# A change to a kernel

A Trainium2 kernel in raw Bass. Each change is traced through the code before it is run; then its result is given, and at the end why.

## The inputs

From the reference program:

~~~python
D_MODEL = 1024
BATCH = 1
SEQ = 256
DEPTH = 2
N_EVEN = (DEPTH + 1) // 2
N_ODD = DEPTH // 2
CONV_WIDTH = 4
NORM_EPS = 1e-6
LRU_WIDTH = D_MODEL
LRU_BLOCKS = 16
LRU_BLOCK = LRU_WIDTH // LRU_BLOCKS
LRU_C = 8.0
SSD_WIDTH = D_MODEL
SSD_HEAD_DIM = 64
SSD_HEADS = SSD_WIDTH // SSD_HEAD_DIM
SSD_GROUPS = 2
SSD_STATE = 128
SSD_CHUNK = 128
SSD_CONV_CH = SSD_WIDTH + 2 * SSD_GROUPS * SSD_STATE
REC_IN = 2 * LRU_WIDTH + SSD_WIDTH + SSD_CONV_CH + SSD_HEADS
REC_OUT = LRU_WIDTH + SSD_WIDTH
ATT_HEADS = 16
ATT_HEAD_DIM = D_MODEL // ATT_HEADS
ATT_WIDTH = ATT_HEADS * ATT_HEAD_DIM
ROPE_DIM = ATT_HEAD_DIM // 4
ROPE_THETA = 500000.0
DILATED_PATTERNS = ((128, 1), (512, 4), (2048, 16))
FFN_HIDDEN = -(-8 * D_MODEL // (3 * 256)) * 256
CHUNK = 64
Q_BLOCK = 128
MLA_HEADS = 8
MLA_Q_LORA = 512
MLA_KV_LORA = 256
MLA_NOPE = 128
MLA_ROPE = 64
MLA_V = 128
MLA_WIDTH = MLA_HEADS * MLA_V
ROPE_BASE = 10000.0
RWKV_HEAD = 64
RWKV_HEADS = D_MODEL // RWKV_HEAD
GLA_HEADS = 4
def setup_inputs(seed=0):
    out = dict(first_inputs(seed))
    for name, value in second_inputs(seed + 1).items():
        if name != "x":
            out[name + "_2"] = value
    return out
def setup_inputs(seed=0):
    import zlib
    import numpy as np
    out = dict(_drawn_inputs(seed))
    spreads = {}
    factors = {'lru_b_r': 8.0,
     'lru_b_i': 8.0,
     'att_norm': 3.026,
     'att_q_norm': 5.515,
     'att_k_norm': 5.918,
     'norm_post_2': 3.047,
     'rwkv_k_a_2': 4.559,
     'rwkv_r_k_2': 4.173}
    for name, (base, spread) in spreads.items():
        noise = np.random.default_rng([zlib.crc32(name.encode()), seed]).standard_normal(out[name].shape)
        drawn = base * np.exp(spread * noise) if base else spread * noise
        out[name] = jnp.asarray(drawn.astype(out[name].dtype))
    for name, factor in factors.items():
        out[name] = (out[name] * factor).astype(out[name].dtype)
    return out
~~~

## The kernel

This version passes the check below. Parts that the changes do not touch are left out, as marked.

~~~python
from contextlib import ExitStack
import numpy as np
import concourse.bass as bass
from concourse import mybir
F32 = mybir.dt.float32
F32R = mybir.dt.float32r
I32 = mybir.dt.int32
ALU = mybir.AluOpType
ACT = mybir.ActivationFunctionType
AX = mybir.AxisListType.X
P = 128
T = 256
TT = T // P
D = 1024
DK = D // P
COLS = 256
EPS = 1e-6
GN_EPS = 64e-5
FFN = 2816
# ... lines 20 to 75 left out
    at, n = {}, 0
    for name, a in parts.items():
        at[name] = (n, n + a.shape[1])
# ... lines 79 to 90 left out
    at, pack, row = {}, 0, 0
# ... lines 92 to 94 left out
        at[name] = (pack, row, n)
# ... lines 96 to 101 left out
IN_AT = {}
# ... lines 103 to 107 left out
    def __init__(self, sem):
        self.sem, self.counts = sem, {}
    def due(self, eng, n=1):
        k = self.counts[id(eng)] = self.counts.get(id(eng), 0) + n
        return k
class Banks:
    def __init__(self, tiles, full, free):
        self.banks, self.filled, self.emptied = list(zip(tiles, full, free)), 0, 0
    def fill(self):
        tile, full, free = self.banks[self.filled % len(self.banks)]
        self.filled += 1
        return tile, free, full.sem
    def empty(self):
        self.emptied += 1
        return self.banks[(self.emptied - 1) % len(self.banks)]
def program(nc, A, out, stop=None):
    with ExitStack() as ctx:
        def sem(name):
            return Count(ctx.enter_context(nc.semaphore(name)))
# ... lines 127 to 129 left out
        COMMON = CONST.shape[1] + PACKS * P + 2 * DK * T + 6 * T + 4 + 56
        common = ctx.enter_context(nc.sbuf_tensor("common", [P, COMMON], F32))
        with nc.sbuf_tensor("arena", [P, AR - COMMON], F32) as arena:
            pass
        KD_ = FFN // P
        UNIT, RAWS, HIGHS = DK * P, 5, 3
        WHOLE = 2 * KD_ * COLS + 2 * 2 * T
        SPLIT_AT, SPLIT = COMMON + WHOLE, 2 * 2 * DK * COLS + 2 * DK * T + 2 * KD_ * T
        psum = [ctx.enter_context(nc.psum_tensor(f"bank{i}", [P, 512], F32))[:, :] for i in range(8)]
# ... lines 139 to 157 left out
        def rounded(*shape, at=None):
# ... lines 159 to 164 left out
            with ExitStack() as room:
                if at > COMMON:
                    room.enter_context(nc.sbuf_tensor(f"below_{views_made[0]}", [P, at - COMMON], F32))
                v = room.enter_context(nc.sbuf_tensor(f"rounded_{views_made[0]}", [P, n], F32R))
            return shaped(v[:, :], shape)
        def apart(at, *shape):
            n = int(np.prod(shape))
            views_made[0] += 1
            with ExitStack() as room:
                room.enter_context(nc.sbuf_tensor(f"below_{views_made[0]}", [P, at - COMMON], F32))
                v = room.enter_context(nc.sbuf_tensor(f"apart_{views_made[0]}", [P, n], F32))
            return shaped(v[:, :], shape)
# ... lines 177 to 182 left out
        ident, ones, ones64, half, tri = (const(n) for n in ("ident", "ones", "ones64", "half", "tri"))
        cols = buf(PACKS * P)
        def col(name, i=0, n=1):
            name, _, l = name.partition("/")
# ... lines 187 to 189 left out
        X = buf(DK, T)
        H = buf(DK, T)
        STAT = buf(4, T)
        biases = buf(4)
# ... lines 194 to 198 left out
        with nc.sbuf_tensor("whole", [P, WHOLE], F32) as whole, nc.sbuf_tensor("parts", [P, SPLIT], F32R) as parts:
# ... lines 200 to 219 left out
        LAST, SUMS, RSTD = buf(16), buf(TT), buf(TT)
# ... lines 221 to 223 left out
        XTOK = spare[:, 0:TT * D].rearrange("p (a b) -> p a b", a=TT)
        XDTE = spare[:, TT * D:TT * D + D]
        BTOK = spare[:, 3 * D:3 * D + 2 * P].rearrange("p (a b) -> p a b", a=2)
# ... lines 227 to 241 stand in the diff
        place[0] = first_base
        Q, K, SQA, RS = (buf(DK, T) for _ in range(4))
        assert place[0] == SPLIT_AT + 4 * slot_floats
# ... lines 245 to 248 left out
        MX, SM = [buf(TT) for _ in range(2)], [buf(TT) for _ in range(4)]
        place[0] = AR - 2 * 3 * D - (PACKS - FIRST_PACKS) * P
        at_modulation = place[0]
        ADA_W, ADA_SUM, PACK2 = buf(2, 3 * D // 2), buf(2, 3 * D // 2), buf(PACKS - FIRST_PACKS, P)
        OUT_HIGHS = [rounded(UNIT, at=at_modulation + 3 * D + 15 + n * UNIT) for n in range(HIGHS)]
        place[0] = at_modulation
# ... lines 255 to 261 stand in the diff
        UNIT_RAW, UNIT_LOW = zip(*[in_place(UNIT) for _ in range(RAWS)])
        assert place[0] == base + WHOLE
# ... lines 264 to 321 left out
        SQT, _, RST = (buf(DK, T) for _ in range(3))
# ... lines 323 to 336 left out
        IU, BQ = ([x.rearrange("p x (k e) c -> p k e x c", e=2) for x in pair] for pair in (INV_UB, KV_UV))
        ZR = BDF
# ... lines 339 to 346 stand in the diff
        unit_used = sem("unit_used")
        layer_high, layer_split, layer_high_again = sem("layer_input_high"), sem("layer_input_split"), sem("layer_input_high_again")
        layer_raw, bonus_sums = sem("layer_input_raw"), sem("bonus_sums")
        vector_step, scalar_step = sem("vector_step_done"), sem("scalar_step_done")
        vbanks = Banks(psum[2:5], [sem(f"full_for_vector_{i}") for i in range(3)],
                       [sem(f"vector_emptied_{i}") for i in range(3)])
        abanks = Banks(psum[5:8], [sem(f"full_for_scalar_{i}") for i in range(3)],
# ... lines 354 to 386 left out
        hidden_ready = sem("hidden_ready")
# ... lines 388 to 419 left out
        rms_ready = sem("rms_ready")
# ... lines 421 to 426 left out
        act_squares = sem("act_squares")
# ... lines 428 to 437 left out
        scaled = sem("scaled")
# ... lines 439 to 445 stand in the diff
        ada_added = [sem("modulation_weights_added_a"), sem("modulation_weights_added_b")]
# ... lines 447 to 450 left out
        pe, dve, act, gp, sp = nc.tensor, nc.vector, nc.scalar, nc.gpsimd, nc.sync
        block = ctx.enter_context(nc.Block())
        def along(c, a, b):
# ... lines 454 to 496 stand in the diff
                self.by_token, self.high, self.per, self.highs = by_token, high, per, highs or UNIT_HIGH
            def through(self, more=0):
                return self.first + self.units - 1 + more
# ... lines 500 to 510 left out
        def load_units(job):
            for i in range(job.units):
                u = job.first + i
                if u >= RAWS:
                    sp.wait_ge(unit_used.sem, u - RAWS + 1)
                for to, frm in job.loads(i, UNIT_RAW[u % RAWS].rearrange("p (k c) -> p k c", k=job.kt)):
                    sp.dma_start(to, frm).then_inc(unit_landed[u % RAWS].sem, 16)
                if u == RAWS - 1:
                    load_rows_and_constants()
        def multiply_units(job, units=None, pieces=None, after=None):
# ... lines 521 to 545 left out
        def multiply_unit(job, i):
# ... lines 547 to 557 left out
            if job.by_token:
                pieces = x[0].shape[1] // job.kt
                at = i % pieces * job.kt
                for n in range(job.width // COLS):
# ... lines 562 to 565 left out
                    for t in range(TT):
                        for k in range(job.kt):
                            for a, b in passes:
                                begins = (at + k, a, b) == (0, 0, 0) and (t == 0 or pieces == 1)
                                ends = at + k == x[0].shape[1] - 1 and (a, b) == passes[-1]
# ... lines 571 to 602 left out
        def take_units(eng, job, step, before=None, only=None):
            for i in range(job.n) if only is None else only:
# ... lines 605 to 608 left out
                step(i, psum[s].rearrange("p (a b) -> p a b", a=2), taken[s].sem, (job.at + i) // 2)
# ... lines 610 to 619 left out
        def two(dst, i, lo=0, n=T):
            if isinstance(i, int):
                return dst[:, 2 * i:2 * i + 2, lo:lo + n]
            return dst[:, bass.ds(i * 2, 2), lo:lo + n]
# ... lines 624 to 627 left out
        def keep(dst, func, lo=0):
            return lambda i, bank, done, rounds: act.activation(two(dst, i, lo), bank, func).then_inc(done, 1)
        def keep_tokens(dst):
            return lambda i, bank, done, rounds: act.activation(tokens(dst, i), bank, ACT.Copy).then_inc(done, 1)
        def add_to_x(i, bank, done, rounds):
            dve.tensor_tensor(two(X, i), bank, two(X, i), ALU.add).then_inc(done, 1)
        def sums_pe(sq, nt, groups=1, ready=squares_ready):
            for g in range(groups):
                bank, free, done = abanks.fill()
                pe.wait_ge(free.sem, free.due(pe))
                for k in range(nt):
                    if k % 2 == 0:
# ... lines 640 to 645 stand in the diff
            return pe.matmul(bank[:, 0:T], ones, sq[:, k + 1, :], start=False, stop=k + 2 == nt)
        def logarithms_act():
            act.preload_act_table_set("natural_log_exp_and_others")
        def rms_act(n, groups=1, row=0, through=None):
            for g in range(row, row + groups):
                bank, full, free = abanks.empty()
                act.wait_ge(full.sem, full.due(act))
                act.activation(STAT[:, g, :], bank[:, 0:T], ACT.Ln, bias=biases[:, 0:1], scale=1.0 / n)\
                   .then_inc(free.sem, 1)
                act.wait_ge(free.sem, free.due(act))
            if through is not None:
                high_act(through)
            act.activation(STAT[:, row:row + groups, :], STAT[:, row:row + groups, :], ACT.Exp, scale=-0.5)\
               .then_inc(rms_ready.sem, 1)
            act.wait_ge(rms_ready.sem, rms_ready.due(act))
# ... lines 661 to 665 left out
        def gained_high_act(k, gain):
            act.activation(H_PARTS[0][:, k, :], X[:, k, :], ACT.Copy, scale=gain(k))\
               .then_inc(first_high.sem, 1)
        def gained_low_v(ks, gain):
            for k in ks:
                dve.wait_ge(first_high.sem, first_high.due(dve))
                dve.scalar_tensor_tensor(H_PARTS[1][:, k, :], X[:, k, :], gain(k), H_PARTS[0][:, k, :].bitcast(F32), ALU.mult, ALU.subtract)\
                   .then_inc(first_split.sem, 1)
        def square_pair_act(i):
            act.activation(two(H, i), two(X, i), ACT.Square)\
               .then_inc(act_squares.sem, 1)
        def stage_parts_act(job, gain, next_highs=None):
# ... lines 678 to 690 left out
        att_gain = lambda k: col("att_norm", k)
# ... lines 692 to 701 left out
        def head_sums_pe(sq, nt, banks, wait=True):
# ... lines 703 to 756 left out
        def unit_columns(w, lo, c=P, k=0):
# ... lines 758 to 762 left out
        def first_proj(w, n, lo, high, rhs=HX):
# ... lines 764 to 769 left out
        rec_oa = Stream(4, 8, MIX[:, 0:DK], unit_columns(A["rec_w_out"][0], 0))
        rec_ob = Stream(4, 8, (DIRECT_HIGH, DIRECT_LOW), unit_columns(A["rec_w_out"][0], 0, P, DK), high="scalar", highs=OUT_HIGHS)
# ... lines 772 to 787 stand in the diff
            w = A["w_in_2"][l]
# ... lines 789 to 798 left out
            def kr_loads(i, slot):
                frm = wv[:, :, IN_AT["kr"]:IN_AT["kr"] + 64]
                return [(slot[:, :, 0:64], frm), (slot[:, :, 64:128], frm)]
            def gv_loads(i, slot):
                lo = IN_AT["gv"] + i // 2 * COLS
# ... lines 804 to 808 left out
            return {
# ... lines 810 to 826 left out
                "go": merge("gla_w_o_2", (OG_HIGH, OG_LOW), "scalar"),
# ... lines 828 to 838 stand in the diff
            at += j.n
# ... lines 840 to 876 left out
        def attend_v(heads, scale, mask, sc, mx, sm, take):
            for i in range(heads + 4):
# ... lines 879 to 889 left out
                if 1 <= i <= heads:
                    dve.wait_ge(probs_ready.sem, probs_ready.due(dve))
                    sums = sm[(i - 1) % 3]
# ... lines 893 to 1078 left out
        def ssd_decays_pe(t, groups):
# ... lines 1080 to 1084 left out
            for h in groups:
                bank, free, done = vbanks.fill()
                pe.wait_ge(free.sem, free.due(pe))
                pe.matmul(bank, ones, flat(ADTRI[:, h:h + 4, :]), start=True, stop=True).then_inc(done, 1)
# ... lines 1089 to 1104 left out
        def ssd_out_pe(t):
            pe.wait_ge(ssd_operand.sem, ssd_operand.due(pe))
            for h in range(0, 16, 4):
                bank, free, done = vbanks.fill()
                pe.wait_ge(free.sem, free.due(pe))
                for n in range(4):
                    e = (h + n) // 2
                    o = bank[:, n * P:n * P + P]
                    last = pe.matmul(o, XTOK[:, t, e * P:e * P + P], SEG[:, h + n, :], start=True, stop=t == 0)
                    if t:
# ... lines 1115 to 1128 stand in the diff
            multiply_units(rec_xb0, pieces=(first_split, 2))
# ... lines 1130 to 1158 left out
            sums_pe(UU[:, 0:4], 4, ready=act_squares)
# ... lines 1160 to 1208 stand in the diff
            bank, free, done = abanks.fill()
            pe.wait_ge(free.sem, free.due(pe))
            sums = flat(ADA_SUM)
# ... lines 1212 to 1214 left out
        def turn_heads_pe(x):
            pe.wait_ge(head_normed.sem, head_normed.due(pe))
            for k in range(0, DK, 2):
                bank, free, done = vbanks.fill()
# ... lines 1219 to 1228 stand in the diff
            modulation_pe(0)
# ... lines 1230 to 1291 left out
        def fill_both(banks):
            pair = [banks.fill() for _ in range(2)]
# ... lines 1294 to 1669 left out
        def rec_v():
# ... lines 1671 to 1735 left out
            dve.wait_ge(rms_ready.sem, rms_ready.due(dve))
# ... lines 1737 to 1745 left out
            take_units(dve, rec_oa, add_to_x, only=range(3, 4))
# ... lines 1747 to 1753 stand in the diff
        def direct_norm_v(k):
# ... lines 1755 to 1761 left out
        def modulate_one_v(l, k, s):
            dve.wait_ge(ada_landed[s].sem, 16 * (l * DK + k + 1))
            if k == 0:
                if s == 0:
                    dve.wait_ge(condition_ready.sem, 1)
                    if l:
                        dve.wait_ge(modulation_summed.sem, l)
                dve.tensor_scalar(ADA_SUM[:, s, :], ADA_W[:, s, :], CA[:, 0:1], None, ALU.mult)\
                   .then_inc(ada_added[s].sem, 1)
            else:
                dve.wait_ge(ada_added[s].sem, l * DK + k)
                dve.scalar_tensor_tensor(ADA_SUM[:, s, :], ADA_W[:, s, :], CA[:, k:k + 1], ADA_SUM[:, s, :],
                    ALU.mult, ALU.add)\
                   .then_inc(ada_added[s].sem, 1)
# ... lines 1776 to 1862 left out
        def ssd_out_v(t):
            here = slice(t * P, t * P + P)
            for k in range(0, DK, 2):
# ... lines 1866 to 1874 left out
                if t:
# ... lines 1876 to 2003 stand in the diff
            dve.wait_ge(head_squares.sem, head_squares.due(dve))
        def scaled_halves_v(job, dst, more, only):
            def step(i, bank, done, rounds):
                dve.tensor_tensor(two(dst, i), bank, over(STAT[:, 0, :], 2, T), ALU.mult).then_inc(done, 1)
# ... lines 2008 to 2030 left out
        def attention_v():
            dve.wait_ge(later_constants.sem, later_constants.due(dve, 16))
            split_v(att_q.first + 3)
            dve.wait_ge(rms_ready.sem, rms_ready.due(dve))
# ... lines 2035 to 2048 left out
            split_v(att_v[1].through())
            rotate_v(K)
# ... lines 2051 to 2057 stand in the diff
            dve.tensor_scalar(k, src, 0.15915494309189535, magic, ALU.mult, ALU.add)\
               .then_inc(vector_step.sem, 1)
# ... lines 2060 to 2098 left out
        def merge_v(job, tmp, more, after=None):
            def step(i, bank, done, rounds):
# ... lines 2101 to 2104 left out
                dve.tensor_tensor(two(M, i), two(M, i), tile, ALU.add).then_inc(merged.sem, 1)
# ... lines 2106 to 2109 left out
        def mla_v(j, l):
# ... lines 2111 to 2119 left out
            more = 5
# ... lines 2121 to 2695 left out
        def rec_act():
# ... lines 2697 to 2792 left out
            for k in range(0, DK, 2):
                act.wait_ge(gated.sem, gated.due(act))
                act.activation(UU[:, k:k + 2, :], XD[:, k:k + 2, :], ACT.Square)\
                   .then_inc(act_squares.sem, 1)
# ... lines 2797 to 2800 left out
            for k in range(0, DK, 2):
                act.wait_ge(direct_normed.sem, direct_normed.due(act, 2))
# ... lines 2803 to 2811 stand in the diff
            act.wait_ge(full.sem, full.due(act))
# ... lines 2813 to 2828 left out
        def head_tokens_act(part, only):
            def step(i, bank, done, rounds):
# ... lines 2831 to 2834 left out
        def att_act():
# ... lines 2836 to 2856 left out
            head_tokens_act(1, range(1))
# ... lines 2858 to 2864 stand in the diff
        def mla_act(j, l):
# ... lines 2866 to 2892 left out
        def rwkv_act(j, l):
            n2 = lambda n: f"{n}_2/{l}"
            act.wait_ge(lora_zeroed.sem, lora_zeroed.due(act))
            act.dma_start(flat(W2)[0:64, 0:D], A["rwkv_w2_2"][l]).then_inc(lora_weights.sem, 16)
            act.dma_start(flat(W2)[64:128, D:2 * D], A["rwkv_a2_2"][l]).then_inc(lora_weights.sem, 16)
# ... lines 2898 to 3157 left out
~~~

## The check

Each version is built for the chip and then run in the instruction-level simulator with its race detector on. The run must end, and the outputs must be finite and agree with the reference within bounds. A version can fail by a data race, a semaphore race, a deadlock, NaN or inf, wrong values, a read of memory that it has not written, or a refusal by the build. The simulator fills memory that was never written with NaN and refuses most reads of bytes that still belong to an earlier tile.

## Change 1, to the kernel above

~~~diff
--- before.py
+++ after.py
@@ -227,15 +227,17 @@
         CBM = spare[:, 3 * D + 2 * P:3 * D + 4 * P].rearrange("p (a b) -> p a b", a=2)
         PREV = spare[:, 3 * D + 4 * P:4 * D + 4 * P].rearrange("p (a b) -> p a b", a=2)
         place[0] = first_base
-        WHOLE_AT, WHOLE_N = UNIT + UNIT // 2, KD_ * P
-        WHOLE_UP, WHOLE_DOWN = ([whole[:, WHOLE_AT + n * WHOLE_N:WHOLE_AT + n * WHOLE_N + k * c].rearrange("p (k c) -> p k c", k=k) for n in range(2)]
-                                for k, c in ((DK, COLS), (KD_, P)))
-        silu_g, hidden = (apart(SPLIT_AT + SPLIT + n * 2 * T, 2, T) for n in range(2))
+        slot_floats = DK * COLS
+        WHOLE_AT = HIGHS * UNIT
+        WHOLE_SLOTS = [whole[:, WHOLE_AT + n * slot_floats:WHOLE_AT + (n + 1) * slot_floats] for n in range(2)]
+        WHOLE_UP = [x.rearrange("p (k g c) -> p k g c", k=DK // 2, g=2) for x in WHOLE_SLOTS]
+        WHOLE_DOWN = [x.rearrange("p (k c) -> p k c", k=2) for x in WHOLE_SLOTS]
+        DOWN_TOK = WHOLE_SLOTS[1].rearrange("p (t d) -> p t d", t=TT)
+        silu_g, hidden = (apart(SPLIT_AT + SPLIT + n * 2 * T, TT, COLS) for n in range(2))
         assert SPLIT_AT + SPLIT + 4 * T <= AR - 2 * 3 * D - (PACKS - FIRST_PACKS) * P
-        slot_floats = DK * COLS
         part_slots = [[parts[:, (2 * s + e) * slot_floats:(2 * s + e + 1) * slot_floats] for e in range(2)] for s in range(2)]
-        UP_W = [[x.rearrange("p (k c) -> p k c", k=DK) for x in pair] for pair in part_slots]
-        DOWN_W = [[x[:, 0:KD_ // 2 * P].rearrange("p (k c) -> p k c", c=P) for x in pair] for pair in part_slots]
+        UP_W = [[x.rearrange("p (k c) -> p k c", k=DK // 2) for x in pair] for pair in part_slots]
+        DOWN_W = [[x.rearrange("p (k c) -> p k c", k=2) for x in pair] for pair in part_slots]
         H_PARTS = [parts[:, (4 + e) * slot_floats:(5 + e) * slot_floats].rearrange("p (k t) -> p k t", t=T) for e in range(2)]
         hidden_at = 6 * slot_floats
         HIDDEN_PARTS = [parts[:, hidden_at + e * KD_ * T:hidden_at + (e + 1) * KD_ * T].rearrange("p (k t) -> p k t", t=T) for e in range(2)]
@@ -255,7 +257,7 @@
         ADTRI, SEG, ECS = (buf(16, P) for _ in range(3))
         assert top_of_recurrent <= AR - 2 * 3 * D - (PACKS - FIRST_PACKS) * P
         place[0] = base
-        assert WHOLE_AT + 2 * WHOLE_N <= HIGHS * UNIT + 2 * DK * T
+        assert WHOLE_AT + 2 * slot_floats <= HIGHS * UNIT + 2 * DK * T
         lent = place[0]
         UNIT_HIGH = [rounded(UNIT) for _ in range(HIGHS)]
         HX = [rounded(DK, T) for _ in range(2)]
@@ -339,8 +341,11 @@
         TMP = [flat(V_)[:, n * 512:n * 512 + 512].rearrange("p (a b) -> p a b", a=2) for n in range(2)]
         TMPG = [flat(GE)[:, n * 512:n * 512 + 512].rearrange("p (a b) -> p a b", a=2) for n in range(2)]
         landed = [sem("weights_landed_a"), sem("weights_landed_b")]
-        product = [sem("half_product_a"), sem("half_product_b")]
-        evicted = [sem("half_evicted_a"), sem("half_evicted_b")]
+        slot_used = [sem("weight_slot_used_a"), sem("weight_slot_used_b")]
+        first_tokens_full = sem("first_tokens_up_full")
+        up_evicted = [sem("up_evicted_first_tokens"), sem("up_evicted_second_tokens")]
+        hidden_turned, down_half_full = sem("hidden_turned"), sem("down_half_full")
+        down_kept, x_added = sem("down_kept"), sem("x_added")
         taken = [sem("half_taken_a"), sem("half_taken_b")]
         unit_landed = [sem(f"unit_landed_{i}") for i in range(RAWS)]
         unit_high, unit_high_s, unit_low = sem("unit_high_by_vector"), sem("unit_high_by_scalar"), sem("unit_low")
@@ -439,7 +444,6 @@
         scales_ready = sem("scales_ready")
         hi_ready = [sem("weights_hi_ready_a"), sem("weights_hi_ready_b")]
         lo_ready = [sem("weights_lo_ready_a"), sem("weights_lo_ready_b")]
-        first_part_used = sem("first_part_used")
         gate_silu, scale_turned = sem("gate_silu"), sem("scale_turned")
         hidden_hi_ready = sem("hidden_hi_ready")
         ada_landed = [sem("modulation_weights_landed_a"), sem("modulation_weights_landed_b")]
@@ -454,43 +458,35 @@
             return c.unsqueeze(2).to_broadcast([P, a, b])
         def over(c, a, b):
             return c.unsqueeze(1).to_broadcast([P, a, b])
-        class Job:
-            def __init__(self, n, loads):
-                self.n, self.loads, self.per = n, loads, 1
+        def up_fill(l, s, j):
+            return l * SLOT_FILLS[s] + j
+        def down_fill(l, u):
+            return l * SLOT_FILLS[u % 2] + UPS + u // 2
+        def landed_fills(s, f):
+            l, at = divmod(f, SLOT_FILLS[s])
+            return 16 * (f + 1 + l * UPS + min(at + 1, UPS))
+        def load_up_half(l, s, j):
+            f = up_fill(l, s, j)
+            if f:
+                sp.wait_ge(lo_ready[s].sem, f)
+            up = A["ffn_w_gate_up"][l].rearrange("(k p) (g n) -> p k g n", p=P, g=2)
+            for g in range(2):
+                sp.dma_start(WHOLE_UP[s][:, :, g, :], up[:, s * 4:s * 4 + 4, g, j * COLS:(j + 1) * COLS]).then_inc(landed[s].sem, 16)
         def load_first_up(l):
             sp.wait_ge(unit_used.sem, last_split[l] + 1)
             for s in range(2):
-                for to, frm in ffn_up[l].loads(s, WHOLE_UP[s]):
-                    sp.dma_start(to, frm).then_inc(landed[s].sem, 16)
+                load_up_half(l, s, 0)
         def load_up(l):
-            job, turns = ffn_up[l], turns_before[l]
-            with sp.Fori(1, UPS) as j:
+            for j in range(1, UPS):
                 for s in range(2):
-                    sp.wait_ge(lo_ready[s].sem, j + turns)
-                    for to, frm in job.loads(j * 2 + s, WHOLE_UP[s]):
-                        sp.dma_start(to, frm).then_inc(landed[s].sem, 16)
+                    load_up_half(l, s, j)
         def load_down(l):
-            job, turns = ffn_down[l], turns_before[l]
-            for q in range(2):
-                sp.wait_ge(lo_ready[q].sem, turns + UPS)
-                for to, frm in job.loads(q, WHOLE_DOWN[q]):
-                    sp.dma_start(to, frm).then_inc(landed[q].sem, 16)
-            with sp.Fori(1, DK // 2) as j:
-                for q in range(2):
-                    sp.wait_ge(lo_ready[1].sem, j * 2 + (turns + UPS + q - 1))
-                    for to, frm in job.loads(j * 2 + q, WHOLE_DOWN[q]):
-                        sp.dma_start(to, frm).then_inc(landed[q].sem, 16)
-        def landed_before(job, s):
-            return 16 * sum(j.per for j in all_jobs if j.at < job.at for i in range(j.n) if (j.at + i) % 2 == s)
+            down = A["ffn_w_down"][l].rearrange("(k p) n -> p k n", p=P)
+            for u in range(UPS):
+                sp.wait_ge(lo_ready[u % 2].sem, down_fill(l, u))
+                sp.dma_start(WHOLE_DOWN[u % 2], down[:, 2 * u:2 * u + 2, :]).then_inc(landed[u % 2].sem, 16)
         def halves(s, job):
             return (job.at + job.n + 1 - s) // 2
-        def column_loads(w, lo, c=COLS, step=COLS):
-            v = w.rearrange("(k p) n -> p k n", p=P)
-            kt = v.shape[1]
-            def loads(i, slot):
-                frm = v[:, :, lo + i * step:lo + i * step + c] if isinstance(i, int) else v[:, :, bass.ds(i * step + lo, c)]
-                return [(slot[:, 0:kt, 0:c], frm)]
-            return loads
         class Stream:
             def __init__(self, n, units, rhs, loads, kt=DK, width=P, by_token=False, high=None, per=1, highs=None):
                 self.n, self.units, self.rhs, self.loads, self.kt, self.width = n, units, rhs, loads, kt, width
@@ -640,6 +636,12 @@
                         pe.wait_ge(ready.sem, ready.due(pe))
                     last = pe.matmul(bank[:, 0:T], ones, sq[:, g * nt + k, :], start=k == 0, stop=k == nt - 1)
                 last.then_inc(done, 1)
+        def token_pair_pe(bank, sq, k):
+            pe.wait_ge(act_squares.sem, act_squares.due(pe))
+            for kk in (k, k + 1):
+                for t in range(TT):
+                    last = pe.matmul(bank[:, t:t + 1], sq[:, kk, t * P:t * P + P], ones[:, 0:1], start=(kk, t) == (0, 0), stop=kk == DK - 1, skip_group_check=True)
+            return last
         def sum_pair_pe(bank, sq, k, nt):
             pe.wait_ge(act_squares.sem, act_squares.due(pe))
             pe.matmul(bank[:, 0:T], ones, sq[:, k, :], start=k == 0, stop=False)
@@ -772,16 +774,8 @@
         att_q, att_k = (first_proj(w_qkv, 4, n * D, "scalar", H_PARTS) for n in range(2))
         att_v = [Stream(2, 4, H_PARTS, token_columns(w_qkv, 2 * D + n * 512), kt=4, width=COLS, high="scalar", by_token=True) for n in range(2)]
         att_out = Stream(4, 8, O, unit_columns(A["att_w_out"][0], 0))
-        def ffn_loads(l):
-            up = A["ffn_w_gate_up"][l].rearrange("(k p) n -> p k n", p=P)
-            def loads(i, slot):
-                lo = 0 if slot is WHOLE_UP[0] else FFN - COLS // 2
-                return [(slot[:, 0:DK, :], up[:, :, bass.ds(i * (COLS // 2) + lo, COLS)])]
-            return loads
-        ffn_up = [Job(2 * FFN // COLS, ffn_loads(l)) for l in range(2)]
-        ffn_down = [Job(DK, column_loads(A["ffn_w_down"][l], 0, P, P)) for l in range(2)]
         UPS = KD_ // 2
-        turns_before = [l * (UPS + DK) for l in range(2)]
+        SLOT_FILLS = [UPS + (UPS + 1) // 2, UPS + UPS // 2]
         stages = [[rec_xb0, rec_xb1, rec_x, rec_dt, rec_gate, rec_za, rec_zb, rec_oa, rec_ob], [att_q, att_k, *att_v, att_out]]
         stage_out = [rec_ob, att_out]
         def second_jobs(l):
@@ -828,11 +822,6 @@
                 "out": merge("w_out_2", (M_HIGH, M_LOW), "scalar"),
             }
         second = [second_jobs(l) for l in range(2)]
-        at = 0
-        all_jobs = [ffn_up[0], ffn_down[0], ffn_up[1], ffn_down[1]]
-        for j in all_jobs:
-            j.at = at
-            at += j.n
         at, job_of = 0, []
         for j in [*stages[0], *stages[1]] + [j for l in range(2) for j in second[l].values()]:
             j.at, j.first = at, len(job_of)
@@ -1115,14 +1104,16 @@
                         last = pe.matmul(o, PREV[:, e // 4, (e % 4) * P:(e % 4) * P + P], ECS[:, h + n, :], start=False, stop=True)
                 last.then_inc(done, 1)
         def out_and_squares_pe(job, sq, pieces=None):
-            bank, done = out_but_last_squares_pe(job, sq, pieces)
-            sum_pair_pe(bank, sq, DK - 2, DK).then_inc(done, 1)
-        def out_but_last_squares_pe(job, sq, pieces=None, begun=False, summed_at=(2, 4, 6)):
+            def feature_pair(bank, sq, k):
+                return sum_pair_pe(bank, sq, k, DK)
+            bank, done = out_but_last_squares_pe(job, sq, pieces, sum_pair=feature_pair)
+            feature_pair(bank, sq, DK - 2).then_inc(done, 1)
+        def out_but_last_squares_pe(job, sq, pieces=None, begun=False, summed_at=(2, 4, 6), sum_pair=token_pair_pe):
             bank, free, done = abanks.fill()
             pe.wait_ge(free.sem, free.due(pe))
             def sum_before_last(i):
                 if i in summed_at:
-                    sum_pair_pe(bank, sq, 2 * summed_at.index(i), DK)
+                    sum_pair(bank, sq, 2 * summed_at.index(i))
             multiply_units(job, range(2, job.units) if begun else None, pieces, sum_before_last)
             return bank, done
         def rec_pe():
@@ -1160,49 +1151,89 @@
             sums_pe(UU[:, 4:8], 4, ready=act_squares)
             multiply_units(rec_oa, range(6, 8))
             return out_but_last_squares_pe(rec_ob, H, (direct_split, 1), summed_at=(3, 5, 7))
-        def three_passes(bank, weights, m, n, x, start, stop):
-            for k in range(n):
-                w_hi, w_lo = (w[:, k, m] for w in weights)
-                x_hi, x_lo = (e[:, k, :] for e in x)
-                pe.matmul(bank, w_hi, x_hi, start=start and k == 0, stop=False)
-                pe.matmul(bank, w_hi, x_lo, start=False, stop=False)
-                last = pe.matmul(bank, w_lo, x_hi, start=False, stop=stop and k == n - 1)
+        PASSES = ((0, 0), (0, 1), (1, 0))
+        turned_banks = []
+        def up_products_pe(s, t, ks=range(DK // 2)):
+            for k in ks:
+                for a, b in PASSES:
+                    last = pe.matmul(psum[t], H_PARTS[a][:, 4 * s + k, t * P:t * P + P], UP_W[s][b][:, k, :],
+                                     start=(s, k, a, b) == (0, 0, 0, 0), stop=(s, k, a) == (1, 3, 1))
             return last
+        def turn_hidden_pe(l, j):
+            for t in range(TT):
+                pe.wait_ge(up_evicted[t].sem, l * UPS + j + 1)
+            bank, free, _ = vbanks.fill()
+            turned_banks.append(bank)
+            pe.wait_ge(free.sem, free.due(pe))
+            for m in range(2):
+                for t in range(TT):
+                    last = pe.transpose(bank[:, m * T + t * P:m * T + t * P + P], hidden[:, t, m * P:m * P + P], ident)
+            last.then_inc(hidden_turned.sem, 1)
+        def down_products_pe(u, bank, t, cs, ends=False):
+            for kk in range(2):
+                k = 2 * u + kk
+                for a, b in PASSES:
+                    for c in cs:
+                        last = pe.matmul(bank[t][c], HIDDEN_PARTS[a][:, k, t * P:t * P + P], DOWN_W[u % 2][b][:, kk, c * 512:c * 512 + 512],
+                                         start=(k, a, b) == (0, 0, 0), stop=ends and kk == 1 and a == 1)
+            return last
+        def turn_down_pe(c):
+            for i in range(2):
+                bank, free, done = vbanks.fill()
+                pe.wait_ge(free.sem, free.due(pe))
+                for n in range(2):
+                    for t in range(TT):
+                        at = c * 512 + (2 * i + n) * P
+                        last = pe.transpose(bank[:, n * T + t * P:n * T + t * P + P], DOWN_TOK[:, t, at:at + P], ident)
+                last.then_inc(done, 1)
         def ffn_pe(l, sums, summed):
-            up, down, turns = ffn_up[l].at // 2, ffn_down[l].at // 2, turns_before[l]
-            pe.wait_ge(lo_ready[0].sem, turns + 1)
+            for s in range(2):
+                pe.wait_ge(lo_ready[s].sem, up_fill(l, s, 0) + 1)
             pe.wait_ge(taken[0].sem, halves(0, stage_out[l]))
             for k in range(0, DK, 2):
                 pe.wait_ge(first_split.sem, first_split.due(pe, 2))
-                for m in range(2):
-                    for a, b in ((0, 0), (0, 1), (1, 0)):
-                        for kk in (k, k + 1):
-                            last = pe.matmul(psum[0][:, m * T:m * T + T], UP_W[0][a][:, kk, m * P:m * P + P], H_PARTS[b][:, kk, :],
-                                             start=(m, kk, a, b) == (0, 0, 0, 0), stop=kk == DK - 1 and a == 1, skip_group_check=True)
-            last.then_inc(product[0].sem, 1)
-            sum_pair_pe(sums, H, DK - 2, DK).then_inc(summed, 1)
-            def up_half(s, j):
-                pe.wait_ge(lo_ready[s].sem, j + (turns + 1))
-                for m in range(2):
-                    last = three_passes(psum[s][:, m * T:m * T + T], UP_W[s], slice(m * P, m * P + P), DK, H_PARTS, True, True)
-                last.then_inc(product[s].sem, 1)
+                last = up_products_pe(k // 4, 0, (k % 4, k % 4 + 1))
+            last.then_inc(first_tokens_full.sem, 1)
+            token_pair_pe(sums, H, DK - 2).then_inc(summed, 1)
             pe.wait_ge(taken[1].sem, halves(1, stage_out[l]))
-            up_half(1, 0)
-            with pe.Fori(1, UPS) as j:
-                for s in range(2):
-                    pe.wait_ge(evicted[s].sem, j + up)
-                    up_half(s, j)
-            with pe.Fori(0, DK // 2) as j:
-                for q in range(2):
-                    pe.wait_ge(hidden_ready.sem, UPS * l + (UPS + 1) // 2)
-                    pe.wait_ge(evicted[q].sem, j + down)
-                    pe.wait_ge(lo_ready[0].sem, j * 2 + (turns + UPS + q + 1))
-                    three_passes(psum[q][:, 0:T], DOWN_W[0], slice(0, P), UPS, [x[:, 0:UPS] for x in HIDDEN_PARTS], True, False)\
-                        .then_inc(first_part_used.sem, 1)
-                    pe.wait_ge(hidden_ready.sem, UPS * (l + 1))
-                    pe.wait_ge(lo_ready[1].sem, j * 2 + (turns + UPS + q + 1))
-                    three_passes(psum[q][:, 0:T], DOWN_W[1], slice(0, P), UPS, [x[:, UPS:] for x in HIDDEN_PARTS], False, True)\
-                        .then_inc(product[q].sem, 1)
+            for s in range(2):
+                up_products_pe(s, 1).then_inc(slot_used[s].sem, 1)
+            for j in range(1, UPS):
+                pe.wait_ge(lo_ready[0].sem, up_fill(l, 0, j) + 1)
+                pe.wait_ge(up_evicted[0].sem, l * UPS + j)
+                up_products_pe(0, 0)
+                turn_hidden_pe(l, j - 1)
+                pe.wait_ge(up_evicted[1].sem, l * UPS + j)
+                up_products_pe(0, 1).then_inc(slot_used[0].sem, 1)
+                pe.wait_ge(lo_ready[1].sem, up_fill(l, 1, j) + 1)
+                up_products_pe(1, 0).then_inc(first_tokens_full.sem, 1)
+                up_products_pe(1, 1).then_inc(slot_used[1].sem, 1)
+            upper = [abanks.fill() for _ in range(TT)]
+            for _, free, _ in upper:
+                pe.wait_ge(free.sem, free.due(pe))
+            bank = [[psum[t], upper[t][0]] for t in range(TT)]
+            for u in range(UPS - 1):
+                pe.wait_ge(lo_ready[u % 2].sem, down_fill(l, u) + 1)
+                pe.wait_ge(hidden_ready.sem, l * UPS + u + 1)
+                for t in range(TT):
+                    if u == 0:
+                        pe.wait_ge(up_evicted[t].sem, (l + 1) * UPS)
+                    last = down_products_pe(u, bank, t, range(2))
+                    if (u, t) == (0, 1):
+                        turn_hidden_pe(l, UPS - 1)
+                last.then_inc(slot_used[u % 2].sem, 1)
+            u = UPS - 1
+            pe.wait_ge(lo_ready[u % 2].sem, down_fill(l, u) + 1)
+            pe.wait_ge(hidden_ready.sem, l * UPS + u + 1)
+            for t in range(TT):
+                down_products_pe(u, bank, t, (0,), True).then_inc(down_half_full.sem, 1)
+            down_products_pe(u, bank, 0, (1,), True).then_inc(upper[0][2], 1)
+            pe.wait_ge(down_kept.sem, 4 * l + 2)
+            turn_down_pe(0)
+            last = down_products_pe(u, bank, 1, (1,), True)
+            last.then_inc(upper[1][2], 1)
+            pe.wait_ge(down_kept.sem, 4 * l + 4)
+            turn_down_pe(1)
         def modulation_pe(l):
             for s in range(2):
                 pe.wait_ge(ada_added[s].sem, (l + 1) * DK)
@@ -1219,10 +1250,8 @@
                 pe.wait_ge(free.sem, free.due(pe))
                 pe.matmul(bank, const("att_rot"), flat(x[:, k:k + 2, :]), start=True, stop=True).then_inc(done, 1)
         def att_pe():
-            pe.wait_ge(evicted[0].sem, (ffn_down[0].at + DK) // 2)
             first_units_by_pieces(att_q, first_split, 2)
             sums_pe(H, DK, ready=act_squares)
-            pe.wait_ge(evicted[1].sem, (ffn_down[0].at + DK) // 2)
             multiply_units(att_q, range(2, 8))
             pe.wait_ge(scale_turned.sem, scale_turned.due(pe))
             turn_pe([STAT[:, 0, t * P:t * P + P] for t in range(TT)], abanks)
@@ -1747,7 +1776,7 @@
             split_v(rec_ob.first + 3)
             for i in range(rec_ob.n):
                 if i in (1, 2):
-                    up_low_v(0, i - 1, 0)
+                    low_fill_v(i - 1, 0)
                 take_units(dve, rec_ob, add_to_x, only=[i])
                 gained_low_v((2 * i, 2 * i + 1), ffn_gain(0))
                 split_v(min(rec_ob.first + 2 * i + 5, rec_ob.through()))
@@ -1876,128 +1905,119 @@
                     dve.tensor_tensor(XD[:, k:k + 2, :], XD[:, k:k + 2, :], Z[:, k:k + 2, :], ALU.mult)\
                        .then_inc(gated.sem, 1)
                     dve.wait_ge(gated.sem, gated.due(dve))
-        def up_low_v(l, s, turn):
-            dve.wait_ge(hi_ready[s].sem, turn + (turns_before[l] + 1))
-            dve.tensor_tensor(UP_W[s][1], WHOLE_UP[s], UP_W[s][0].bitcast(F32), ALU.subtract)\
+        def low_fill_v(s, f):
+            dve.wait_ge(hi_ready[s].sem, f + 1)
+            dve.tensor_tensor(part_slots[s][1], WHOLE_SLOTS[s], part_slots[s][0].bitcast(F32), ALU.subtract)\
                .then_inc(lo_ready[s].sem, 1)
         def ffn_v(l):
-            up, down, turns = ffn_up[l].at // 2, ffn_down[l].at // 2, turns_before[l]
-            def down_low_part(j, q, h):
-                dve.wait_ge(hi_ready[h].sem, j * 2 + (turns + UPS + q + 1))
-                dve.tensor_tensor(DOWN_W[h][1], WHOLE_DOWN[q][:, h * UPS:h * UPS + UPS, :], DOWN_W[h][0].bitcast(F32), ALU.subtract)\
-                   .then_inc(lo_ready[h].sem, 1)
-            def up_turn(j, more):
-                dve.wait_ge(product[0].sem, j + (up + 1))
-                dve.tensor_tensor(silu_g, psum[0].rearrange("p (a b) -> p a b", a=2), over(STAT[:, 0, :], 2, T), ALU.mult)\
-                   .then_inc(evicted[0].sem, 1)
-                if more:
-                    up_low_v(l, 0, j + 1)
-                else:
-                    down_low_part(0, 0, 0)
-                dve.wait_ge(product[1].sem, j + (up + 1))
-                dve.wait_ge(gate_silu.sem, gate_silu.due(dve))
-                dve.tensor_tensor(hidden, psum[1].rearrange("p (a b) -> p a b", a=2), silu_g, ALU.mult)\
-                   .then_inc(evicted[1].sem, 1)
-                dve.wait_ge(evicted[1].sem, j + (up + 1))
-                dve.tensor_tensor(hidden, hidden, over(STAT[:, 0, :], 2, T), ALU.mult)\
-                   .then_inc(vector_step.sem, 1)
-                dve.wait_ge(vector_step.sem, vector_step.due(dve))
-                dve.tensor_copy(two(HIDDEN_PARTS[0], j), hidden)\
-                   .then_inc(hidden_hi_ready.sem, 1)
-                dve.wait_ge(hidden_hi_ready.sem, j + (UPS * l + 1))
-                dve.tensor_tensor(two(HIDDEN_PARTS[1], j), hidden, two(HIDDEN_PARTS[0], j).bitcast(F32), ALU.subtract)\
-                   .then_inc(hidden_ready.sem, 1)
-                dve.wait_ge(hidden_ready.sem, j + (UPS * l + 1))
-                if more:
-                    up_low_v(l, 1, j + 1)
-                else:
-                    down_low_part(0, 0, 1)
+            def next_fill(s, j):
+                low_fill_v(s, up_fill(l, s, j + 1) if j < UPS - 1 else down_fill(l, s))
+            def gate_tokens(t, j):
+                dve.wait_ge(gate_silu.sem, 2 * (l * UPS + j) + t + 1)
+                dve.scalar_tensor_tensor(hidden[:, t, :], psum[t][:, COLS:], RSTD[:, t:t + 1], silu_g[:, t, :], ALU.mult, ALU.mult)\
+                   .then_inc(up_evicted[t].sem, 1)
+            def hidden_low(j):
+                bank, _, free = vbanks.empty()
+                dve.wait_ge(hidden_hi_ready.sem, l * UPS + j + 1)
+                dve.tensor_tensor(two(HIDDEN_PARTS[1], j), bank.rearrange("p (a b) -> p a b", a=2), two(HIDDEN_PARTS[0], j).bitcast(F32), ALU.subtract)\
+                   .then_inc(free.sem, 1)
+                dve.wait_ge(free.sem, free.due(dve))
+                dve.nop().then_inc(hidden_ready.sem, 1)
             dve.wait_ge(rms_ready.sem, rms_ready.due(dve))
             for j in range(UPS):
-                up_turn(j, j < UPS - 1)
+                next_fill(0, j)
+                gate_tokens(0, j)
+                gate_tokens(1, j)
+                next_fill(1, j)
+                hidden_low(j)
                 modulate_one_v(l, j // 2, j % 2)
-            def down_low_parts(j, q):
-                for h in range(2):
-                    down_low_part(j, q, h)
-            def down_add(j, q):
-                dve.wait_ge(product[q].sem, j + (down + 1))
-                tile = X[:, 2 * j + q, :] if isinstance(j, int) else X[:, bass.ds(j * 2 + q, 1), :].rearrange("p a b -> p (a b)")
-                dve.tensor_tensor(tile, psum[q][:, 0:T], tile, ALU.add)\
-                   .then_inc(evicted[q].sem, 1)
-            def next_input(j):
+            for u in range(2, UPS):
+                low_fill_v(u % 2, down_fill(l, u))
+                if UPS + u - 2 < 2 * DK:
+                    modulate_one_v(l, (UPS + u - 2) // 2, (UPS + u - 2) % 2)
+            def add_pair(i):
+                bank, full, free = vbanks.empty()
+                dve.wait_ge(full.sem, full.due(dve))
+                dve.tensor_tensor(two(X, i), bank.rearrange("p (a b) -> p a b", a=2), two(X, i), ALU.add)\
+                   .then_inc(free.sem, 1)
+                dve.wait_ge(free.sem, free.due(dve))
+                dve.nop().then_inc(x_added.sem, 1)
+            def next_input(i):
                 if l == 0:
-                    gained_low_v((2 * j, 2 * j + 1), att_gain)
-            for j in range(DK // 2 - 1):
-                down_low_parts(j, 1)
-                down_add(j, 0)
-                modulate_one_v(l, (UPS + 2 * j) // 2, (UPS + 2 * j) % 2)
-                if j:
-                    next_input(j - 1)
-                down_low_parts(j + 1, 0)
-                down_add(j, 1)
-                if UPS + 2 * j + 1 < 2 * DK:
-                    modulate_one_v(l, (UPS + 2 * j + 1) // 2, (UPS + 2 * j + 1) % 2)
-            down_low_parts(DK // 2 - 1, 1)
-            down_add(DK // 2 - 1, 0)
-            next_input(DK // 2 - 2)
+                    gained_low_v((2 * i, 2 * i + 1), att_gain)
             split_v((att_q, second[0]["cq"])[l].first + 1)
-            down_add(DK // 2 - 1, 1)
-            next_input(DK // 2 - 1)
-        def up_high_act(l, s, turn):
-            act.wait_ge(landed[s].sem, turn * 16 + (landed_before(ffn_up[l], s) + 16))
-            if turn:
-                act.wait_ge(product[s].sem, turn + ffn_up[l].at // 2)
-            act.activation(UP_W[s][0], WHOLE_UP[s], ACT.Copy)\
+            add_pair(0)
+            add_pair(1)
+            next_input(0)
+            next_input(1)
+            add_pair(2)
+            add_pair(3)
+            next_input(2)
+            next_input(3)
+        def high_fill_act(s, f):
+            act.wait_ge(landed[s].sem, landed_fills(s, f))
+            if f:
+                act.wait_ge(slot_used[s].sem, f - f // SLOT_FILLS[s] * (1 - s))
+            act.activation(part_slots[s][0], WHOLE_SLOTS[s], ACT.Copy)\
                .then_inc(hi_ready[s].sem, 1)
+        def token_rms_act(n):
+            bank, full, free = abanks.empty()
+            act.wait_ge(full.sem, full.due(act))
+            act.activation(RSTD, bank[:, 0:TT], ACT.Ln, bias=biases[:, 0:1], scale=1.0 / n)\
+               .then_inc(free.sem, 1)
+            act.wait_ge(free.sem, free.due(act))
+            act.activation(RSTD, RSTD, ACT.Exp, scale=-0.5)\
+               .then_inc(rms_ready.sem, 1)
+            act.wait_ge(rms_ready.sem, rms_ready.due(act))
         def ffn_act(l):
-            up, down, turns = ffn_up[l].at // 2, ffn_down[l].at // 2, turns_before[l]
-            rms_act(D)
-            def up_turn(j, more):
-                if more:
-                    up_high_act(l, 0, j + 1)
-                else:
-                    act.wait_ge(landed[0].sem, landed_before(ffn_down[l], 0) + 16)
-                    down_high_part(0, 0, 0)
-                act.wait_ge(evicted[0].sem, j + (up + 1))
-                act.activation(silu_g, silu_g, ACT.Silu)\
+            def next_fill(s, j):
+                high_fill_act(s, up_fill(l, s, j + 1) if j < UPS - 1 else down_fill(l, s))
+            def gate_tokens(t):
+                act.activation(silu_g[:, t, :], psum[t][:, 0:COLS], ACT.Silu, scale=RSTD[:, t:t + 1])\
                    .then_inc(gate_silu.sem, 1)
-                if more:
-                    up_high_act(l, 1, j + 1)
-                else:
-                    down_high_part(0, 0, 1)
-            def down_high_part(j, q, h):
-                if j == q == 0:
-                    act.wait_ge(product[h].sem, up + UPS)
-                elif h == 0:
-                    act.wait_ge(first_part_used.sem, j * 2 + (DK * l + q))
-                elif q == 1:
-                    act.wait_ge(product[0].sem, j + (down + 1))
-                else:
-                    act.wait_ge(product[1].sem, j + down)
-                act.activation(DOWN_W[h][0], WHOLE_DOWN[q][:, h * UPS:h * UPS + UPS, :], ACT.Copy)\
-                   .then_inc(hi_ready[h].sem, 1)
-            def down_high_parts(j, q):
-                act.wait_ge(landed[q].sem, j * 16 + (landed_before(ffn_down[l], q) + 16))
-                for h in range(2):
-                    down_high_part(j, q, h)
-            def next_input(i):
-                for q in range(2):
-                    act.wait_ge(evicted[q].sem, i + (down + 1))
-                    if l == 0:
-                        gained_high_act(2 * i + q, att_gain)
-                square_pair_act(i)
+            def hidden_high(j):
+                act.wait_ge(hidden_turned.sem, l * UPS + j + 1)
+                act.activation(two(HIDDEN_PARTS[0], j), turned_banks[l * UPS + j].rearrange("p (a b) -> p a b", a=2), ACT.Copy)\
+                   .then_inc(hidden_hi_ready.sem, 1)
+            token_rms_act(D)
             for j in range(UPS):
-                up_turn(j, j < UPS - 1)
+                next_fill(0, j)
+                act.wait_ge(first_tokens_full.sem, l * UPS + j + 1)
+                gate_tokens(0)
+                act.wait_ge(slot_used[1].sem, up_fill(l, 1, j) + 1)
+                gate_tokens(1)
+                next_fill(1, j)
+                hidden_high(j)
             logarithms_act()
-            down_high_parts(0, 1)
-            for j in range(1, DK // 2):
-                down_high_parts(j, 0)
-                next_input(j - 1)
-                down_high_parts(j, 1)
-            act.wait_ge(lo_ready[1].sem, turns + UPS + DK - 1)
+            for u in range(2, UPS):
+                high_fill_act(u % 2, down_fill(l, u))
+            def keep_down(t, c, bank):
+                act.activation(DOWN_TOK[:, t, c * 512:c * 512 + 512], bank, ACT.Copy)\
+                   .then_inc(down_kept.sem, 1)
+            def next_high(i):
+                act.wait_ge(x_added.sem, 4 * l + i + 1)
+                if l == 0:
+                    for k in (2 * i, 2 * i + 1):
+                        gained_high_act(k, att_gain)
             if l == 0:
                 high_act(att_q.first + 1)
-            next_input(DK // 2 - 1)
+            for t in range(TT):
+                act.wait_ge(down_half_full.sem, 2 * l + t + 1)
+                keep_down(t, 0, psum[t])
+            upper = [abanks.empty() for _ in range(TT)]
+            for t in range(TT):
+                bank, full, free = upper[t]
+                act.wait_ge(full.sem, full.due(act))
+                keep_down(t, 1, bank)
+                act.wait_ge(down_kept.sem, 4 * l + 3 + t)
+                act.nop().then_inc(free.sem, 1)
+                free.due(act)
+                if t == 0:
+                    next_high(0)
+            square_pair_act(0)
+            for i in range(1, 4):
+                next_high(i)
+                square_pair_act(i)
         def square_heads_v(x, sq):
             dve.tensor_tensor(sq, x, x, ALU.mult)\
                .then_inc(head_squares.sem, 1)
@@ -2051,7 +2071,7 @@
             dve.nop().then_inc(keys_ready.sem, 1)
             attend_pairs_v()
             for s in range(2):
-                up_low_v(1, s, 0)
+                low_fill_v(s, up_fill(1, s, 0))
             stage_parts_v(att_out, ffn_gain(1))
         def reduce_angle_v(src, dst, k, tmp):
             magic = float(3 << 22)
@@ -2803,9 +2823,9 @@
                 act.activation(DIRECT_HIGH[:, k:k + 2, :], XD[:, k:k + 2, :], ACT.Copy)\
                    .then_inc(direct_high.sem, 1)
             high_act(rec_ob.first + 2)
-            up_high_act(0, 0, 0)
+            high_fill_act(0, 0)
             high_act(rec_ob.first + 3)
-            up_high_act(0, 1, 0)
+            high_fill_act(1, 0)
             stage_parts_act(rec_ob, ffn_gain(0), lambda i: high_act(min(rec_ob.first + 2 * i + 5, rec_ob.through())))
         def modulation_act(l):
             bank, full, free = abanks.empty()
@@ -2858,7 +2878,7 @@
             act.wait_ge(head_normed.sem, head_normed.due(act))
             attend_pairs_act()
             for s in range(2):
-                up_high_act(1, s, 0)
+                high_fill_act(s, up_fill(1, s, 0))
             stage_parts_act(att_out, ffn_gain(1))
         def keep_one(dst):
             return lambda i, bank, done, rounds: act.activation(dst, bank[0:dst.shape[0], 0, :], ACT.Copy).then_inc(done, 1)
~~~

### Trace

1. Hunks in order.
- Layout: `WHOLE_AT`, two 2048-float `WHOLE_SLOTS`, views `WHOLE_UP`, `WHOLE_DOWN`, `DOWN_TOK`; `UP_W`, `DOWN_W` reshaped; `silu_g`, `hidden` become token-major.
- Semaphores: `product`, `evicted`, `first_part_used` go; `slot_used`, `first_tokens_full`, `up_evicted`, `hidden_turned`, `down_half_full`, `down_kept`, `x_added` come.
- SP loads: `Job` and `Fori` go; fills are numbered by `up_fill` and `down_fill`.
- PE: `token_pair_pe`, `turn_hidden_pe`, `down_products_pe`, `turn_down_pe`, new `ffn_pe`; two `evicted` waits leave `att_pe`.
- DVE and ACT: new `ffn_v`, `ffn_act`, `low_fill_v`, `high_fill_act`, `token_rms_act` through `RSTD`; renamed calls in the recurrent and attention parts.

2. Space. `UNIT` is 1024, so `WHOLE_AT` = 3072 and the slots occupy 3072..5120 and 5120..7168. The assert's limit is 3072 + 4096 = 7168, so it holds exactly. The old slots ran 1536..7168, and the new range is inside that. The slots now lie over `HX` and clear of `UNIT_HIGH` and the raws: `UNIT_HIGH` is 0..3072 and raws start at 7168. An early `high_act(att_q.first + 1)` therefore cannot strike a slot or `DOWN_TOK`.

3. Fill arithmetic. `UPS` = 11 and `SLOT_FILLS` = [17, 16]. Slot 0, fill 11 (first down): `16 * (12 + 0 + 11)` = 368, and the DMAs give 11·32 + 16 = 368. Slot 0, fill 17 (layer 1): 16·(18+11+1) = 480, and 448 + 32 = 480. Slot 1, fill 16: 464 = 432 + 32. Each load waits `lo_ready[s] >= f`, so no two fills share the semaphore in flight. Counts agree.

4. Are the split slots overwritten early? `high_fill_act` waits `slot_used[s] >= f - f // SLOT_FILLS[s] * (1 - s)`. Slot 0 gets 11 up increments and five for u = 0, 2, 4, 6, 8, that is 16 for 17 fills. Fill 17 waits 16, which does not cover u = 10. However ACT earlier waited `upper[1]`'s full semaphore, incremented by the last u = 10 product, and the Trainium skill (TensorE) states that matmuls complete in program order. The reads are covered. The DVE low write follows `hi_ready`, after that wait.

5. Up products. `up_products_pe` takes k-tile `4 * s + k`, matching the load `s * 4:s * 4 + 4`; the slot is k·512 + g·256 + c, so gate is columns 0..255 and up 256..511. Output is 128 tokens by 512 floats, one 2 KiB bank. Start occurs once at (0,0,0,0), stop at s=1, k=3, a=1. The first trip feeds pairs (0,0/1), (0,2/3), (1,0/1), (1,2/3).

6. Does any pair of engines meet in `psum[0]` or `psum[1]`? ACT reads after `first_tokens_full` or `slot_used[1]` (16l+j+1); DVE reads after `gate_silu` 2(11l+j)+t+1; PE writes again after `up_evicted[t] >= l * UPS + j`. Down trip u = 0 waits `(l + 1) * UPS`. The chain is closed at j = 0, 5 and 10.

7. `silu_g` and `hidden` reuse. ACT's next `silu_g[:, t]` follows PE products that waited `up_evicted[t]`. DVE's next `hidden[:, 0]` follows `first_tokens_full`, issued after the transposes of j-1 in the PE stream. Both are ordered. Transposed columns m·256 + t·128 fit `two(HIDDEN_PARTS[0], j)`.

8. Norm. `token_pair_pe` writes columns 0 and 1 of one bank with a start only at (0,0). The Trainium skill (PSUM) says that such a start clears the bits of the whole bank over the written quadrants, so t = 1's first write overwrites and later ones add. `RSTD` is written by Ln and Exp before readers: ACT waits `rms_ready` itself, DVE too. Scale by row then equals silu(g·r)·(u·r), the old value. `RSTD`'s address follows from lines left out; its `buf(TT)` call alone does not show an overlap.

9. `hidden_low` and `add_pair` increment `free`, wait `free.due(dve)`, then signal by a nop. A nop is no completion signal by itself, but the wait precedes it. Is the wait strict? That needs DVE's count to match all `free` increments on those banks; the other users are left out, while `rms_act` shows the convention, and `free.due(act)` after ACT's nop keeps it. The `full` semaphores are neither incremented nor counted for hidden turns, so they stay matched.

10. Deadlock in the up loop. PE at j=1 needs `lo_ready[0] >= 2`; ACT gives fill 1 after `slot_used[0] >= 1`, set in the first trip; DVE follows with low. Turn 0 needs `up_evicted` 1, 1, from DVE before it waits for `hidden_hi_ready`. Then `lo_ready[1] >= 2` comes from fills that precede `hidden_high(0)` and `hidden_low(0)`. At j = 10 the fills are down 0 and 1; PE does u = 0, then turns hidden 10, after which ACT and DVE go on to u = 2. No cycle.

11. Deadlock and memory at the end. PE finishes c = 0 and ACT writes `DOWN_TOK` over slot 1 after `down_half_full`; PE had waited slot 1's last `lo_ready`, so DVE's reads are finished. PE waits `down_kept >= 4l+2`, transposes two banks, then computes the remaining c = 1 bank. ACT's `next_high(0)` needs `x_added` 1, available from those transposes. ACT then evicts t = 1, reaches `down_kept` 4l+4, and PE turns the second half. DVE's `next_input(1)` needs only `x_added` 2 on ACT's side. Pairs 0..3 map to X tiles 0..7. It runs out cleanly.

12. Removed waits in `att_pe`. `evicted` guarded `psum[0]` and `psum[1]`; now PE itself waited `down_kept >= 4l+2`, after ACT's reads. The next slot load also waits `unit_used`, behind DVE's adds that saw the transposes. Covered.

13. Modulation. Calls are 11, then u = 2..6 give 11..15, so 16 in order. `turned_banks` needs PE traced before ACT; the block bodies' order is left out.

14. Operands. `scalar_tensor_tensor` has one PSUM input; the moving operand is 512 wide; ACT reads PSUM and writes SBUF. All legal. No certain fault was found. The riskiest access is ACT's write of `DOWN_TOK` over the weight slot, closed by `lo_ready` through `down_half_full`. The forecast is a pass, with the unseen placement of `RSTD`, the `free` counts and tracing order as remaining doubt.

Verdict before the run: it passes the check (chance of passing: 77 in 100).

### Result

The version passed the check. It also gave the right result on a Trainium2 chip.

## Why change 1 passed

A near version deadlocked:

~~~text
DeadlockException: Deadlock detected!
simulate(): machine quiescent with 34 timeline(s) still parked — deadlock:
  core 0 I-15498: parked on SemWait { wait: SyncWait { sync_type: semaphore, id: 239, ant_name: Some("weights_hi_ready_a"), wait_mode: sem_ge_imm, wait_value: Some(18), wait_reg: None }, receive_overhead_ns: 7 }
  core 0 I-19259: parked on SemWait { wait: SyncWait { sync_type: semaphore, id: 102, ant_name: Some("weight_slot_used_a"), wait_mode: sem_ge_imm, wait_value: Some(17), wait_reg: None }, receive_overhead_ns: 8 }
[cut]
~~~

From that version to this one:

~~~diff
--- before.py
+++ after.py
@@ -1958,5 +1958,5 @@
             act.wait_ge(landed[s].sem, landed_fills(s, f))
             if f:
-                act.wait_ge(slot_used[s].sem, f)
+                act.wait_ge(slot_used[s].sem, f - f // SLOT_FILLS[s] * (1 - s))
             act.activation(part_slots[s][0], WHOLE_SLOTS[s], ACT.Copy)\
                .then_inc(hi_ready[s].sem, 1)
~~~

The near version broke at the count that lets ACT refill slot 0 for layer 1. `SLOT_FILLS` is [17, 16]. In one layer PE increments `slot_used[0]` 11 times for the up fills and 5 times for u = 0, 2, 4, 6, 8. The loop is `for u in range(UPS - 1)`, and u = 10, also in slot 0, signals through `down_half_full` and the `upper` banks instead. That gives 16 increments for 17 fills; slot 1 has 16 for 16.

The near version waited for `f`. At `up_fill(1, 0, 0)` = 17 that asks for a 17th increment, which PE makes only after layer 1's first fill. The message shows this: I-19259 is parked on `weight_slot_used_a` at 17, and I-15498 on `weights_hi_ready_a` at 18, the value `low_fill_v(0, 17)` waits for as `f + 1`. The message prints no source lines, but in the printed code only `high_fill_act` waits on `slot_used[0]` and only `low_fill_v` waits on `hi_ready[0]`, so both waits belong to fill 17.

`f - f // SLOT_FILLS[s] * (1 - s)` asks for 17 - 1 = 16, so it is met. The smaller count does not name u = 10's reads. Those are covered because ACT had already waited on `upper[1]`'s full semaphore, set by u = 10's last product, and the Trainium skill (TensorE) says matmuls complete in program order. The deciding rule, a wait above the increments that can arrive, comes from the code and the message.

The trace in hindsight. Step 4 decided it: it counted 16 increments for 17 fills, found that fill 17 waits for 16, and showed why u = 10's reads are still covered. Step 3's 368, 480 and 464 recount correctly.

Step 14 named the `DOWN_TOK` write as the riskiest access; the near version shows that the `slot_used` count of step 4 was at least as fragile.

The pass settles for this build the doubts in steps 8, 9 and 13: where `RSTD` lies, the `free` counts, and the tracing order behind `turned_banks`. All three rested on lines left out. Step 12's `unit_used` argument also rests on `last_split`, which is left out.

To carry over. When a slot's last use signals through another semaphore, count increments against fills over a whole layer. Then check that the next layer's wait value can be reached and that another wait covers the uncounted use.
